# A change to a kernel

A Trainium2 kernel in Tile. Each change is traced through the code before it is run; then its result is given, and at the end why.

## The inputs

From the reference program:

~~~python
D_MODEL = 2048
BATCH = 1
SEQ = 256
DEPTH = 4
N_MIXERS = 3
EPS = 1e-6
A_GROUPS = ((128, 1), (512, 4), (2048, 16))
A_N_GROUPS = 3
A_HEADS_PER_GROUP = 8
A_HEAD_DIM = 128
A_WIDTH = A_HEADS_PER_GROUP * A_HEAD_DIM
A_QKV_COLS = 3 * A_N_GROUPS * A_WIDTH
A_IN_COLS = A_QKV_COLS + A_WIDTH
A_ROT_DIM = A_HEAD_DIM // 4
A_ROPE_THETA = 500000.0
A_BLOCK = 128
B_WIDTH = D_MODEL
B_CONV_WIDTH = 31
B_IN_COLS = 3 * B_WIDTH
C_QK_DIM = 256
C_HEADS = D_MODEL // C_QK_DIM
C_V_DIM = 2 * C_QK_DIM
C_QK_WIDTH = C_HEADS * C_QK_DIM
C_V_WIDTH = C_HEADS * C_V_DIM
C_IN_COLS = 2 * C_QK_WIDTH + 2 * C_V_WIDTH
C_CHUNK = 128
C_ROPE_THETA = 10000.0
N_A = (DEPTH + 2) // 3
N_B = (DEPTH + 1) // 3
N_C = DEPTH // 3
kernel_name = "hybrid_dilated_conv_retention_trunk"
_drawn_inputs = setup_inputs
def setup_inputs(seed: int = 0) -> dict:
    key = jax.random.key(seed)
    ks = jax.random.split(key, 16)
    f32 = jnp.float32
    def dense(k, shape, fan_in):
        return jax.random.normal(k, shape, f32) * (fan_in ** -0.5)
    x = jax.random.normal(ks[0], (BATCH, SEQ, D_MODEL), f32)
    offset = jax.random.randint(ks[1], (BATCH, 1), 0, 4096, dtype=jnp.int32)
    positions = (jnp.arange(SEQ, dtype=jnp.int32)[None, :] + offset).astype(jnp.int32)
    norm_w = 1.0 + 0.02 * jax.random.normal(ks[2], (DEPTH, D_MODEL), f32)
    final_norm_w = 1.0 + 0.02 * jax.random.normal(ks[3], (D_MODEL,), f32)
    a_w_in = dense(ks[4], (N_A, D_MODEL, A_IN_COLS), D_MODEL)
    a_w_out = dense(ks[5], (N_A, A_WIDTH, D_MODEL), A_WIDTH)
    b_w_in = dense(ks[6], (N_B, D_MODEL, B_IN_COLS), D_MODEL)
    b_conv_w = dense(ks[7], (N_B, B_CONV_WIDTH, B_WIDTH), B_CONV_WIDTH)
    b_conv_b = 0.01 * jax.random.normal(ks[8], (N_B, B_WIDTH), f32)
    b_ln_w = 1.0 + 0.02 * jax.random.normal(ks[9], (N_B, B_WIDTH), f32)
    b_ln_b = 0.01 * jax.random.normal(ks[10], (N_B, B_WIDTH), f32)
    b_w_out = dense(ks[11], (N_B, B_WIDTH, D_MODEL), B_WIDTH)
    c_w_in = dense(ks[12], (N_C, D_MODEL, C_IN_COLS), D_MODEL)
    c_w_out = dense(ks[13], (N_C, C_V_WIDTH, D_MODEL), C_V_WIDTH)
    return {"x": x, "positions": positions, "norm_w": norm_w, "final_norm_w": final_norm_w,
            "a_w_in": a_w_in, "a_w_out": a_w_out,
            "b_w_in": b_w_in, "b_conv_w": b_conv_w, "b_conv_b": b_conv_b,
            "b_ln_w": b_ln_w, "b_ln_b": b_ln_b, "b_w_out": b_w_out,
            "c_w_in": c_w_in, "c_w_out": c_w_out}
def setup_inputs(seed=0):
    import zlib
    import numpy as np
    out = dict(_drawn_inputs(seed))
    spreads = {}
    factors = {'final_norm_w': 2.944, 'b_conv_b': 5.45, 'b_ln_w': 5.218, 'b_ln_b': 8.0}
    for name, (base, spread) in spreads.items():
        noise = np.random.default_rng([zlib.crc32(name.encode()), seed]).standard_normal(out[name].shape)
        drawn = base * np.exp(spread * noise) if base else spread * noise
        out[name] = __import__('jax').numpy.asarray(drawn.astype(out[name].dtype))
    for name, factor in factors.items():
        out[name] = (out[name] * factor).astype(out[name].dtype)
    return out
~~~

## The kernel

This version passes the check below. Parts that the changes do not touch are left out, as marked.

~~~python
import math
from collections import deque
from contextlib import ExitStack
import numpy as np
import concourse.bass as bass
from concourse import mybir
from concourse._compat import with_exitstack
F32 = mybir.dt.float32
F32R = mybir.dt.float32r
I32 = mybir.dt.int32
AF = mybir.ActivationFunctionType
OP = mybir.AluOpType
PSUM = bass.MemoryType.PSUM
D = 2048
S = 256
KT = D // 128
EPS = 1e-6
NEG = -1e30
A_GCOLS = 3072
A_QKV = 9216
TAPS = 31
BUD = 4.7
BUD2 = 5.5
LOV = 46
PAD = TAPS - 1
NH_C = 8
TWO_PI = 2.0 * math.pi
PI_LO = 3.1415925
CW1 = 6.28125
CW2 = float(np.float32(math.floor((TWO_PI - CW1) * 2.0 ** 17) / 2.0 ** 17))
CW3 = float(np.float32(TWO_PI - CW1 - CW2))
MAGIC = 12582912.0
class Piece:
    def __init__(self, src, kk, n, mm, after=None, before=None, lo="v", budget=3.0):
        self.src, self.kk, self.n = src, kk, n
        self.mm, self.after, self.before, self.lo, self.budget = mm, after, before, lo, budget
        self.prep = None
@with_exitstack
def tile_hybrid_trunk(ctx: ExitStack, tc, x, positions, norm_w, final_norm_w, a_w_in, a_w_out,
                      b_w_in, b_conv_w, b_conv_b, b_ln_w, b_ln_b, b_w_out, c_w_in, c_w_out,
                      ident_d, mask_d, decay_d, freq_d, out):
    nc = tc.nc
    T, V, A, G = nc.tensor, nc.vector, nc.scalar, nc.gpsimd
    glob = ctx.enter_context(tc.tile_pool(name="glob", bufs=1))
    wpool = ctx.enter_context(tc.tile_pool(name="w", bufs=3))
    psum = ctx.enter_context(tc.tile_pool(name="psum", bufs=1, space=PSUM))
    ctx.enter_context(tc.manual_schedule())
    def ps_acc():
        return psum.tile([128, 512], F32, name="ps_acc", tag="acc", bufs=4)
    def ps_s():
        return psum.tile([128, 512], F32, name="ps_s", tag="s", bufs=2)
    def ps_t():
        return psum.tile([128, 512], F32, name="ps_t", tag="t", bufs=2)
    ident = glob.tile([128, 128], F32, name="ident")
    ones = glob.tile([128, 128], F32, name="ones")
    eps = glob.tile([128, 1], F32, name="eps")
    masks = glob.tile([128, 768], F32, name="masks")
    nw = glob.tile([128, KT, 4], F32, name="nw")
    bw = glob.tile([128, KT, 34], F32, name="bw")
    ropeA = glob.tile([32, 2, S], F32, name="ropeA")
    ropeC = glob.tile([128, 2, S], F32, name="ropeC")
    rstd = glob.tile([128, S], F32, name="rstd")
    rstd_p = glob.tile([128, S], F32, name="rstd_p")
    rcol = glob.tile([128, 2], F32, name="rcol")
    ssq = glob.tile([128, 2, S], F32, name="ssq")
    freq = glob.tile([128, 4], F32, name="freq")
    X = [glob.tile([128, 2, S], F32, name=f"x{i}") for i in range(8)]
    XHL = [glob.tile([128, 2, 2, S], F32R, name=f"xhl{i}") for i in range(8)]
    side, slow, rare = deque(), deque(), deque()
    scope = {}
    def open_scope(name, ntmp=5):
        def f():
            scope["ntmp"] = ntmp
            flush()
            if "stack" in scope:
                scope["stack"].close()
            st = ExitStack()
            scope["stack"] = st
            scope["pool"] = st.enter_context(tc.tile_pool(name=name, bufs=1, reuse_waits="tile"))
        return f
    def lt(shape, dt, tag, bufs=1):
        return scope["pool"].tile(shape, dt, name=tag, tag=tag, bufs=bufs)
    def tmp(shape):
        return lt(shape, F32, "tmp", scope["ntmp"])
    def push(cost, fn, brk=False, front=False):
        (side.appendleft if front else side.append)((cost, fn, brk))
    def pop(budget, avail):
        done = False
        while side and avail > 0 and (side[0][0] <= budget or not done):
            c, fn, brk = side.popleft()
            fn()
            done = True
            budget -= c
            avail -= 1
            if brk:
                break
    def flush():
        while side or slow or rare:
            for q in (slow, rare):
                if q:
                    q.popleft()()
            if side:
                side.popleft()[1]()
    def mm_ws(np_, p, kts, hold, xs, nb=1):
        def f(wh, wl):
            if p == 0:
                hold["ps"] = [ps_acc() for _ in range(nb)]
            last = p == np_ - 1
            kk = len(kts)
            order = [(nt, i) for nt in range(2 * nb) for i in range(kk)]
            if hold.get("kouter") and p == 0:
                order = [(nt, i) for i in range(kk) for nt in range(2 * nb)]
            for nt, i in order:
                xh, xl = xs(kts[i])
                ps = hold["ps"][nt // 2][:, (nt % 2) * S:(nt % 2 + 1) * S]
                w_h = wh[:, i, nt * 128:(nt + 1) * 128]
                w_l = wl[:, i, nt * 128:(nt + 1) * 128]
                st = p == 0 and nt % 2 == 0 and i == 0
                T.matmul(ps, w_h, xh, start=st, stop=False, skip_group_check=True)
                T.matmul(ps, w_h, xl, start=False, stop=False, skip_group_check=True)
                T.matmul(ps, w_l, xh, start=False, stop=last and i == kk - 1, skip_group_check=True)
        return f
    def mm_xs2(np_, p, kts, hold, xs):
        def f(wh, wl):
            if p == 0:
                hold["ps"] = [ps_acc()]
            kk = len(kts)
            for t in range(2):
                for i in range(kk):
                    ps = hold["ps"][0][:, t * 256:(t + 1) * 256]
                    xh, xl = (v[:, t * 128:(t + 1) * 128] for v in xs(kts[i]))
                    T.matmul(ps, xh, wh[:, i, :], start=p == 0 and t == 0 and i == 0, stop=False,
                             skip_group_check=True)
                    T.matmul(ps, xh, wl[:, i, :], start=False, stop=False, skip_group_check=True)
                    T.matmul(ps, xl, wh[:, i, :], start=False, stop=p == np_ - 1 and i == kk - 1,
                             skip_group_check=True)
        return f
    def mm_xs(np_, p, kts, hold, xs):
        def f(wh, wl):
            if p == 0:
                hold["ps"] = [ps_acc(), ps_acc()]
            kk = len(kts)
            order = [(i, t) for i in range(kk) for t in range(2)]
            if p == np_ - 1:
                order = [(i, t) for t in range(2) for i in range(kk)]
            for i, t in order:
                ps = hold["ps"][t]
                xh, xl = (v[:, t * 128:(t + 1) * 128] for v in xs(kts[i]))
                T.matmul(ps, xh, wh[:, i, :], start=p == 0 and i == 0, stop=False)
                T.matmul(ps, xh, wl[:, i, :], start=False, stop=False)
                T.matmul(ps, xl, wh[:, i, :], start=False, stop=p == np_ - 1 and i == kk - 1)
        return f
    def x_of(kt):
        return XHL[kt // 2][:, kt % 2, 0], XHL[kt // 2][:, kt % 2, 1]
    pieces = []
    def wslab(w, kt0, kk, c0, n):
        return w[kt0 * 128:(kt0 + kk) * 128, c0:c0 + n].rearrange("(k p) n -> p k n", p=128)
    def chunk_ws(w, c0, nk, after, xs=x_of, kt0=0, before=None, lo=lambda p: "v", budget=3.0, hold=None,
                 mm=None):
        hold = {} if hold is None else hold
        mm = mm or mm_ws
        np_ = nk // 8
        for p in range(np_):
            kts = list(range(p * 8, p * 8 + 8))
            pieces.append(Piece(wslab(w, kt0 + p * 8, 8, c0, 256), 8, 256, mm(np_, p, kts, hold, xs),
                                after=(lambda: after(hold["ps"][0])) if p == np_ - 1 else None,
                                before=before if p == 0 else None, lo=lo(p), budget=budget))
    def group_ws(w, c0, nk, after, xs, before=None, budget=3.0, lo=lambda p: "v"):
        holds = [{}, {}]
        np_ = nk // 4
        for p in range(np_):
            kts = list(range(p * 4, p * 4 + 4))
            for e in range(2):
                def done(e=e):
                    for b in range(2):
                        after(c0 // 256 + 2 * e + b, holds[e]["ps"][b])
                pieces.append(Piece(wslab(w, p * 4, 4, c0 + e * 512, 512), 4, 512,
                                    mm_ws(np_, p, kts, holds[e], xs, nb=2),
                                    after=done if p == np_ - 1 else None,
                                    before=before if p == 0 and e == 0 else None, lo=lo(p), budget=budget))
    def defer_first(n0, s1, s2, last=1):
        pieces[n0 + last].prep = s1
        def f(after=pieces[n0 + last].after):
            s2()
            after()
        pieces[n0 + last].after = None
        pieces[n0 + last + 1].prep = f
    def chunk_xs(w, c0, nk, after, xs=x_of, before=None, budget=3.0):
        hold = {}
        np_ = nk // 4
        for p in range(np_):
            kts = list(range(p * 4, p * 4 + 4))
            pieces.append(Piece(wslab(w, p * 4, 4, c0, 512), 4, 512, mm_xs(np_, p, kts, hold, xs),
                                after=(lambda: after(hold["ps"])) if p == np_ - 1 else None,
                                before=before if p == 0 else None, budget=budget))
    def row2(r):
        return r[:, None, :].to_broadcast([128, 2, S])
    def v3(ap):
        return ap.rearrange("p (n t) -> p n t", n=2)
    def norm_stats(perm_in, want_perm, want_col):
        def s1():
            ps = ps_t()
            for j in range(2):
                T.matmul(ps[:, 0:S], ones, ssq[:, j], start=j == 0, stop=j == 1)
            dst = rstd_p if perm_in else rstd
            A.activation(dst, ps[:, 0:S], AF.Sqrt, bias=eps)
            V.reciprocal(dst, dst)
            if want_perm and not perm_in:
                V.tensor_copy(rstd_p.rearrange("p (a b m) -> p a b m", a=4, b=4),
                              rstd.rearrange("p (m b a) -> p a b m", b=4, a=4))
        def s2():
            src = rstd_p if want_perm else rstd
            ps = ps_t()
            for t in range(2):
                T.transpose(ps[:, t * 128:(t + 1) * 128], src[:, t * 128:(t + 1) * 128], ident)
            V.tensor_copy(rcol, ps[:, 0:S].rearrange("p (t q) -> p t q", t=2)[:, :, 0])
        return s1, (s2 if want_col else None)
    def accum_ssq(c, sq):
        if c == 0:
            G.tensor_copy(ssq, sq)
        else:
            G.tensor_tensor(ssq, ssq, sq, op=OP.add)
    late = {}
    def new_x(c, ps, layer, perm):
        V.tensor_tensor(X[c], v3(ps), X[c], op=OP.add)
        if layer is None:
            return
        w = [nw[:, 2 * c + j, layer:layer + 1] for j in range(2)]
        hold = {}
        def hi():
            if perm:
                xw = hold["xw"] = tmp([128, 2, S])
                for j in range(2):
                    A.activation(xw[:, j].rearrange("p (a b m) -> p a b m", a=4, b=4),
                                 X[c][:, j].rearrange("p (m b a) -> p a b m", b=4, a=4), AF.Copy, scale=w[j])
                A.activation(XHL[c][:, :, 0], xw, AF.Copy)
            else:
                for j in range(2):
                    A.activation(XHL[c][:, j, 0], X[c][:, j], AF.Copy, scale=w[j])
            hold["sq"] = tmp([128, 2, S])
            A.activation(hold["sq"], X[c], AF.Square)
        def lo():
            if perm:
                V.tensor_tensor(XHL[c][:, :, 1], hold["xw"], XHL[c][:, :, 0].bitcast(F32), op=OP.subtract)
            else:
                for j in range(2):
                    V.scalar_tensor_tensor(XHL[c][:, j, 1], X[c][:, j], w[j], XHL[c][:, j, 0].bitcast(F32),
                                           op0=OP.mult, op1=OP.subtract)
            accum_ssq(c, hold["sq"])
        def both(prev):
            if prev:
                prev()
            hi()
        prev = late.pop("lo", None)
        if c < 7:
            late["lo"] = lo
            slow.append(lambda: both(prev))
        else:
            while slow:
                slow.popleft()()
            both(prev)
            lo()
    def rope_tables(dst, P, pos, f, sgn):
        a = tmp([128, S])[:P]
        n = tmp([128, S])[:P]
        V.tensor_scalar(a, pos, f, None, op0=OP.mult)
        V.tensor_scalar(n, a, 1.0 / TWO_PI, MAGIC, op0=OP.mult, op1=OP.add)
        V.tensor_scalar(n, n, MAGIC, None, op0=OP.subtract)
        for c in (CW1, CW2, CW3):
            V.scalar_tensor_tensor(a, n, -c, a, op0=OP.mult, op1=OP.add)
        V.tensor_scalar(a, a, PI_LO, -PI_LO, op0=OP.min, op1=OP.max)
        A.activation(n, a, AF.Sin, scale=0.5)
        A.activation(dst[:, 1], a, AF.Sin)
        V.tensor_tensor(n, n, n, op=OP.mult)
# ... lines 275 to 277 left out
    def load_pos(perm):
        pi = lt([128, S], I32, "tmp", scope["ntmp"])
        A.dma_start(pi, bass.AP(tensor=positions.tensor, offset=positions.offset, ap=[[0, 128], [1, S]]))
        pf = tmp([128, S])
        if perm:
            V.tensor_copy(pf.rearrange("p (a b m) -> p a b m", a=4, b=4),
                          pi.rearrange("p (m b a) -> p a b m", b=4, a=4))
        else:
            V.tensor_copy(pf, pi)
        return pf
    tc_open = []
    def layer_a(L, wi, wo, first, next_layer, final):
        st = {}
        VT, QK, ZT, OT = {}, {}, {}, {}
        def enter():
            open_scope("start" if first else f"a{L}", 7)()
            if first:
                start()
        def start():
# ... lines 297 to 302 left out
            for c4 in range(4):
                for t in range(2):
                    for a in range(2):
                        src = bass.AP(tensor=x.tensor, offset=x.offset + (2 * t + a) * D + c4 * 512,
                                      ap=[[4 * D, 4], [16 * D, 16], [1, 512]])
                        nc.sync.dma_start(xin[c4][a * 64:(a + 1) * 64, t, :], src)
                if c4 < 3:
                    load(c4)
# ... lines 311 to 316 left out
            B_ = {}
            def prep(c4):
# ... lines 319 to 325 left out
                for c in (2 * c4, 2 * c4 + 1):
# ... lines 327 to 330 left out
                    for j in range(2):
                        w = nw[:, 2 * c + j, L:L + 1]
                        V.scalar_tensor_tensor(XHL[c][:, j, 1], p3[:, j], w, XHL[c][:, j, 0].bitcast(F32),
                                               op0=OP.mult, op1=OP.subtract)
            def keep(c4):
                for c in (2 * c4, 2 * c4 + 1):
                    p3 = v3(B_[c])
                    sq = tmp([128, 2, S])
                    A.activation(sq, B_[c], AF.Square)
                    accum_ssq(c, sq)
                    for j in range(2):
                        V.tensor_copy(X[c][:, j].rearrange("p (m b a) -> p a b m", b=4, a=4),
                                      p3[:, j].rearrange("p (a b m) -> p a b m", a=4, b=4))
# ... lines 344 to 365 left out
        def params():
            pos, par = {}, []
            for h in range(2):
# ... lines 369 to 374 left out
                par.append(t)
            def turn(h):
                ps = ps_t()
                for i in range(8):
                    T.transpose(ps[:, i * 34:(i + 1) * 34], par[h][:, i * 128:(i + 1) * 128], ident[:34, :34])
                V.tensor_copy(bw[:, h * 8:(h + 1) * 8], ps[:, 0:272].rearrange("p (k c) -> p k c", c=34))
# ... lines 381 to 387 left out
        def after_v(g, half):
            def f(ps):
                v = lt([128, 2, 512], F32, "v", 7)
                VT[g, half] = v
                A.activation(v[:, 0], ps[0], AF.Copy, scale=rcol[:, 0:1])
                V.tensor_scalar(v[:, 1], ps[1], rcol[:, 1:2], None, op0=OP.mult)
            return f
        def after_qk(g, w, hp):
            def f(ps):
                q = lt([128, 2, S], F32, "qk", 8)
                QK[g, w, hp] = q
                V.tensor_tensor(q, v3(ps), row2(rstd_p), op=OP.mult)
                sw = tmp([128, 2, S])[:32]
                V.stream_shuffle(sw, q[:32], [(i + 16) % 32 for i in range(32)])
                G.tensor_tensor(q[:32], q[:32], ropeA[:, 0:1].to_broadcast([32, 2, S]), op=OP.mult)
                G.tensor_tensor(sw, sw, ropeA[:, 1:2].to_broadcast([32, 2, S]), op=OP.mult)
                G.tensor_tensor(q[:32], q[:32], sw, op=OP.add)
            return f
        def attention(hp):
            units = [(h, qt) for h in range(2) for qt in range(2)]
            U = {}
            scale = 128.0 ** -0.5
            def scores(u):
# ... lines 411 to 428 left out
                U[u] = p
            def turn(u):
                p = U[u]
                ps = ps_t()
                for b in range(4):
                    T.transpose(ps[:, b * 128:(b + 1) * 128], p[:, b * 128:(b + 1) * 128], ident)
                pt = tmp([128, 512])
                A.activation(pt, ps, AF.Copy)
                U[u] = pt
            def values(u):
# ... lines 439 to 447 left out
                blocks = [(0, 0, g0), (0, 1, g0 + 128), (1, qt, g1), (2, qt, g1 + 128)]
                for n, (g, kt, b) in enumerate(blocks):
                    T.matmul(ps, VT[g, hd // 4][:, kt, cs], pt[:, b:b + 128], start=n == 0, stop=n == 3)
                A.activation(o[:, h, qt * 128:(qt + 1) * 128], ps, AF.Copy)
            for n in range(7):
                def group(n=n):
                    if n >= 3:
                        values(units[n - 3])
                    if 2 <= n < 6:
                        turn(units[n - 2])
                    if n < 4:
                        scores(units[n])
                push(2.9, group, brk=True)
        def after_gate(hp):
            def f(ps):
                g = lt([128, 2, S], F32, "g", 3)
                V.tensor_tensor(g, v3(ps), row2(rstd_p), op=OP.mult)
                def z():
                    A.activation(g, g, AF.Silu)
                    zf = tmp([128, 2, S])
                    for h in range(2):
                        V.tensor_tensor(zf[:, h].rearrange("p (m b a) -> p a b m", b=4, a=4),
                                        OT[hp, "o"][:, h].rearrange("p (a b m) -> p a b m", a=4, b=4),
                                        g[:, h].rearrange("p (a b m) -> p a b m", a=4, b=4), op=OP.mult)
                    z_ = lt([128, 2, 2, S], F32R, "v", 7)
                    ZT[hp] = z_
                    A.activation(z_[:, :, 0], zf, AF.Copy)
                    V.tensor_tensor(z_[:, :, 1], zf, z_[:, :, 0].bitcast(F32), op=OP.subtract)
                push(1.5, z, front=hp < 3)
            return f
        s1, s2 = norm_stats(first, True, True)
        n0 = len(pieces)
        for i, (half, g) in enumerate((h, g) for h in range(2) for g in range(3)):
            chunk_xs(wi, g * A_GCOLS + 2048 + half * 512, KT, after_v(g, half), before=enter if i == 0 else None)
        defer_first(n0, s1, s2, 3)
        def qk(hp):
            for g in range(3):
                for w in range(2):
                    af = after_qk(g, w, hp)
                    if g == 2 and w == 1:
                        def af(ps, af=af):
                            af(ps)
                            attention(hp)
                    chunk_ws(wi, g * A_GCOLS + w * 1024 + hp * 256, KT, af)
        def gate(hp):
            chunk_ws(wi, A_QKV + hp * 256, KT, after_gate(hp), budget=4.6)
        for hp in range(4):
            qk(hp)
        for hp in range(4):
            gate(hp)
        def z_of(kt):
            return ZT[kt // 2][:, kt % 2, 0], ZT[kt // 2][:, kt % 2, 1]
        if not final:
            for c in range(8):
                chunk_ws(wo, c * 256, 8, lambda ps, c=c: new_x(c, ps, next_layer, False), xs=z_of,
                         before=flush if c == 0 else None, hold={"kouter": c == 0})
            return
        fin = {}
        def turn_x(c):
            def f():
                ps = ps_t()
                for j in range(2):
                    for t in range(2):
                        T.transpose(ps[:, (j * 2 + t) * 128:(j * 2 + t + 1) * 128],
                                    X[c][:, j, t * 128:(t + 1) * 128], ident)
                A.activation(X[c], ps, AF.Copy)
            return f
        def prep():
            for c in range(8):
                push(1.5, turn_x(c))
        pieces[n0].prep = prep
        def evict(c, t, ps):
            y = fin["y", c, t] = lt([128, 512], F32, "qk", 8)
            for e in range(2):
                V.tensor_tensor(y[:, e * 256:(e + 1) * 256].rearrange("p (j f) -> p j f", j=2),
                                ps[:, e * 256:(e + 1) * 256].rearrange("p (j f) -> p j f", j=2),
                                X[2 * c + e][:, :, t * 128:(t + 1) * 128], op=OP.add)
            A.activation(tmp([128, 512]), y, AF.Square, accum_out=fin["s"][:, t, c:c + 1])
            if c < 3:
                G.tensor_tensor(y, y, fin["fw", c // 2][:, c % 2], op=OP.mult)
        def finish(t):
            r = lt([128, 2], F32, "yr", 2)
            V.tensor_reduce(r[:, 0:1], fin["s"][:, t], mybir.AxisListType.X, OP.add)
            A.activation(r[:, 1:2], r[:, 0:1], AF.Sqrt, bias=eps, scale=1.0 / D)
            V.reciprocal(r[:, 1:2], r[:, 1:2])
            for c in (0, 2, 1, 3):
# ... lines 534 to 536 left out
                elif c == 0:
                    A.activation(y, y, AF.Copy, scale=r[:, 1:2])
                else:
                    V.tensor_scalar(y, y, r[:, 1:2], None, op0=OP.mult)
                nc.sync.dma_start(out[0, t * 128:(t + 1) * 128, c * 512:(c + 1) * 512], y)
        def after_out(c):
            def f(ps):
                for t in range(2):
                    evict(c, t, ps[t])
                    if c == 3:
                        finish(t)
            return f
        def enter_out():
            flush()
            fin["s"] = lt([128, 2, 4], F32, "ys")
            A.activation(lt([128, 1], F32, "warm"), eps, AF.Sqrt)
            for e in range(2):
                fw = fin["fw", e] = lt([128, 2, 512], F32, "v", 7)
                nc.sync.dma_start(fw, bass.AP(tensor=final_norm_w.tensor, offset=final_norm_w.offset + e * 1024,
                                              ap=[[0, 128], [1, 1024]]))
        for c in range(4):
            chunk_xs(wo, c * 512, 8, after_out(c), xs=z_of, before=enter_out if c == 0 else None)
    def layer_b(L, wi, wo, next_layer):
        CT, GT, ZT = {}, {}, {}
        ln = {}
        HEAD = 4
        def tok(ps, t):
            return ps[:, t * 256:(t + 1) * 256]
        def turn(src, dst):
            ps = ps_acc()
            for j in range(2):
                for t in range(2):
                    T.transpose(ps[:, j * S + t * 128:j * S + (t + 1) * 128], src[:, t, j * 128:(j + 1) * 128], ident)
            A.activation(dst, v3(ps), AF.Copy)
        def after_glu(c):
            def f(ps):
                sg = lt([128, 2, 256], F32, "sg", 2)
                for t in range(2):
                    A.activation(sg[:, t], tok(ps, t), AF.Sigmoid, scale=rcol[:, t:t + 1])
                ln["sg", c] = sg
            return f
        def after_val(c):
            def f(ps):
                sg = ln.pop(("sg", c))
                def m_():
                    for t in range(2):
                        V.scalar_tensor_tensor(sg[:, t], tok(ps, t), rcol[:, t:t + 1], sg[:, t],
                                               op0=OP.mult, op1=OP.mult)
                def t_():
                    u = lt([128, 2, PAD + S], F32, "u", 4)
                    G.memset(u[:, :, 0:PAD], 0.0)
                    turn(sg, u[:, :, PAD:])
                    conv(c, u)
                if c == 0:
                    m_()
                else:
                    slow.append(m_)
                slow.append(t_)
            return f
        def conv(c, u):
            ct = lt([128, 2, S], F32, "big", 19)
            CT[c] = ct
            st = {}
            def taps(k):
                def f():
                    if k == 0:
                        st["ps"] = [(ps_t if c % 2 else ps_s)() for _ in range(2)]
                    acc = [b[:, 0:S] for b in st["ps"]]
                    for j in range(2):
                        w = bw[:, 2 * c + j, k:k + 1]
                        src = u[:, j, k:k + S]
                        if k == 0:
                            A.activation(acc[j], src, AF.Identity, bias=bw[:, 2 * c + j, 31:32], scale=w)
                        else:
                            V.scalar_tensor_tensor(ct[:, j] if k == TAPS - 1 else acc[j], src, w, acc[j],
                                                   op0=OP.mult, op1=OP.add)
                return f
            for k in range(TAPS):
                push(0.78 if k else 0.1, taps(k))
                if k == 16 and c > 0:
                    push(0.0, lambda: rare.append(lambda: moments(c - 1)))
            if c == 7:
                layernorm()
        def add_to(key, src):
            if key in ln:
                G.tensor_tensor(ln[key], ln[key], src, op=OP.add)
            else:
                ln[key] = lt([128, 2, S], F32, key)
                G.tensor_copy(ln[key], src)
        D = {}
        def sq1(c, eng=None):
            D[c] = tmp([128, 2, S])
            (eng or G).tensor_tensor(D[c], CT[c], row2(ln["shift"]), op=OP.subtract)
        def sq2(c):
            A.activation(D[c], D[c], AF.Square)
        def sq3(c):
            add_to("lsq", D.pop(c))
        def moments(c):
            add_to("lsum", CT[c])
            if c == HEAD - 1:
                def mean():
                    ps = ln["ps"] = ps_acc()
                    for j in range(2):
                        T.matmul(ps[:, 0:S], ones, ln["lsum"][:, j], start=j == 0, stop=j == 1)
                def keep():
                    ln["shift"] = lt([128, S], F32, "shift")
                    A.activation(ln["shift"], ln["ps"][:, 0:S], AF.Copy, scale=8.0 / HEAD)
                rare.append(mean)
                rare.append(keep)
                for k in range(HEAD + 2):
                    def stage(k=k):
                        if k >= 2:
                            sq3(k - 2)
                        if 1 <= k <= HEAD:
                            sq2(k - 1)
                        if k < HEAD:
                            sq1(k)
                    rare.append(stage)
            elif c >= HEAD:
                for fn in (sq1, sq2, sq3):
                    rare.append(lambda fn=fn: fn(c))
        def layernorm():
            def st1():
                while rare:
                    rare.popleft()()
                sq1(7, V)
                sq2(7)
            def st2():
                for key, last in (("lsum", CT[7]), ("lsq", D[7])):
                    ps = ln["p" + key] = ps_acc()
                    for n, src in enumerate((ln[key][:, 0], ln[key][:, 1], last[:, 0], last[:, 1])):
                        T.matmul(ps[:, 0:S], ones, src, start=n == 0, stop=n == 3)
            def st3():
                mu = ln["mu"] = lt([128, S], F32, "mu")
                A.activation(mu, ln["plsum"][:, 0:S], AF.Copy)
                d = tmp([128, S])
                V.tensor_tensor(d, mu, ln["shift"], op=OP.subtract)
                V.tensor_tensor(d, d, d, op=OP.mult)
                r = ln["r"] = lt([128, S], F32, "lr")
                V.tensor_tensor(r, ln["plsq"][:, 0:S], d, op=OP.subtract)
                V.tensor_scalar(r, r, 0.0, None, op0=OP.max)
                A.activation(r, r, AF.Sqrt, bias=eps)
                V.reciprocal(r, r)
            push(1.0, st1, brk=True)
            push(1.0, st2, brk=True)
            push(2.0, st3, brk=True)
            def n1(c):
                (V if c < 2 else G).tensor_tensor(CT[c], CT[c], row2(ln["mu"]), op=OP.subtract)
                V.tensor_tensor(CT[c], CT[c], row2(ln["r"]), op=OP.mult)
            def n2(c):
                for j in range(2):
                    kt = 2 * c + j
                    A.activation(CT[c][:, j], CT[c][:, j], AF.Silu, bias=bw[:, kt, 33:34],
                                 scale=bw[:, kt, 32:33])
            def n3(c):
                V.tensor_tensor(CT[c], CT[c], GT[c], op=OP.mult)
                zh, zl = (lt([128, 2, S], F32R, "big", 19) for _ in range(2))
                ZT[c] = (zh, zl)
                A.activation(zh, CT[c], AF.Copy)
            def n4(c):
                zh, zl = ZT[c]
                V.tensor_tensor(zl, CT[c], zh.bitcast(F32), op=OP.subtract)
            def group(n):
                def f():
                    if n >= 2:
                        n4(n - 2)
                    if 1 <= n < 9:
                        n3(n - 1)
                    if n < 8:
                        n1(n)
                        n2(n)
                    if n >= 2:
                        ln["z"] = n - 2
                return f
            for n in range(10):
                push(2.0, group(n))
        def after_gate(c):
            def f(ps):
                sg = lt([128, 2, 256], F32, "sg", 2)
                for t in range(2):
                    A.activation(sg[:, t], tok(ps, t), AF.Silu, scale=rcol[:, t:t + 1])
                def t_():
                    GT[c] = lt([128, 2, S], F32, "big", 19)
                    turn(sg, GT[c])
                slow.append(t_)
            return f
        s1, s2 = norm_stats(False, False, True)
        n0 = len(pieces)
        def lo(p):
            return "g" if 6 <= len(pieces) - n0 < LOV else "v"
        for c in range(8):
            chunk_ws(wi, 2048 + c * 256, KT, after_glu(c), before=open_scope(f"b{L}") if c == 0 else None,
                     lo=lo, budget=BUD, mm=mm_xs2)
            chunk_ws(wi, c * 256, KT, after_val(c), lo=lo, budget=BUD, mm=mm_xs2)
        defer_first(n0, s1, s2)
        for c in range(8):
            chunk_ws(wi, 4096 + c * 256, KT, after_gate(c), lo=lo, budget=BUD2, mm=mm_xs2)
        def z_of(kt):
            return ZT[kt // 2][0][:, kt % 2], ZT[kt // 2][1][:, kt % 2]
        def ready():
            while slow:
                slow.popleft()()
            while ln.get("z", -1) < 1:
                side.popleft()[1]()
        for g in range(2):
            group_ws(wo, g * 1024, KT, lambda c, ps: new_x(c, ps, next_layer, False), z_of,
                     before=ready if g == 0 else None, budget=5.0)
    def layer_c(L, wi, wo, next_layer):
        st, ZT = {}, {}
        def enter():
            open_scope(f"c{L}")()
            st["rope"] = lt([128, 2, S], F32, "rope")
        def fold():
            for i in range(2):
                V.tensor_tensor(st["rope"][:, i], ropeC[:, i], rstd, op=OP.mult)
        def after_qk(h, w):
            def f(ps):
                o = lt([128, 2, S], F32, "qk", 3)
                st[w, h] = o
                m1 = tmp([128, 2, S])
                m2 = tmp([128, 2, S])
                V.tensor_tensor(m1, v3(ps), st["rope"][:, 0:1].to_broadcast([128, 2, S]), op=OP.mult)
                V.tensor_tensor(m2, v3(ps), st["rope"][:, 1:2].to_broadcast([128, 2, S]), op=OP.mult)
                V.tensor_tensor(o[:, 0], m1[:, 0], m2[:, 1], op=OP.subtract)
                V.tensor_tensor(o[:, 1], m1[:, 1], m2[:, 0], op=OP.add)
                if w == 0:
                    dc = lt([128, 384], F32, "dec", 2)
                    A.dma_start(dc, decay_d[h])
                    st["d", h] = dc
            return f
        def split(x, shape, tag):
            hi, lo = lt(shape, F32R, tag + "h"), lt(shape, F32R, tag + "l")
            A.activation(hi, x, AF.Copy)
            V.tensor_tensor(lo, x, hi.bitcast(F32), op=OP.subtract)
            return hi, lo
        def after_v(h):
            def f(ps):
                v = lt([128, 2, 512], F32, "v")
                m = lt([128, 4], F32, "vm", 2)
                for t in range(2):
                    A.activation(v[:, t], ps[t], AF.Copy, scale=rcol[:, t:t + 1], accum_out=m[:, t:t + 1])
                V.tensor_scalar(m[:, 2:4], m[:, 0:2], 1.0 / 512, None, op0=OP.mult)
                for t in range(2):
                    V.tensor_scalar(v[:, t], v[:, t], m[:, 2 + t:3 + t], None, op0=OP.subtract)
                st["v", h] = v
                retention(h)
            return f
        def after_gate(h):
            def f(ps):
                g = st["g", h] = lt([128, 2, 512], F32, "g")
                for t in range(2):
                    A.activation(g[:, t], ps[t], AF.Silu, scale=rcol[:, t:t + 1])
                if h == 7:
                    gated(h)
            return f
        def retention(h):
            def r0():
                st["vs", h] = split(st.pop(("v", h)), [128, 2, 512], "v")
            def r1():
                q, k = st.pop((0, h)), st.pop((1, h))
                ps = ps_s()
                for d in range(2):
                    T.matmul(ps[:, 0:256], k[:, d, 0:128], q[:, d, :], start=d == 0, stop=d == 1,
                             skip_group_check=True)
                for d in range(2):
                    T.matmul(ps[:, 256:384], k[:, d, 128:256], q[:, d, 128:256], start=False, stop=d == 1,
                             skip_group_check=True)
                s_ = lt([128, 384], F32, "s")
                V.tensor_tensor(s_, ps[:, 0:384], st.pop(("d", h)), op=OP.mult)
                st["s", h] = split(s_, [128, 384], "s")
            def r2():
                (vh, vl), (sh, sl) = st.pop(("vs", h)), st.pop(("s", h))
                o = st["o", h] = [ps_t(), ps_t()]
                for t in range(2):
                    for j in range(t + 1):
                        c = j * 256 + (t - j) * 128
                        for n, (a, b) in enumerate(((sh, vh), (sh, vl), (sl, vh))):
                            T.matmul(o[t], a[:, c:c + 128], b[:, j], start=j == 0 and n == 0,
                                     stop=j == t and n == 2)
                r = st["r", h] = lt([128, 4], F32, "ro", 2)
                for t in range(2):
                    A.activation(tmp([128, 512]), o[t], AF.Square, accum_out=r[:, t:t + 1])
                A.activation(r[:, 2:4], r[:, 0:2], AF.Sqrt, bias=eps, scale=1.0 / 512)
                V.reciprocal(r[:, 2:4], r[:, 2:4])
            push(1.3, r0)
            push(2.5, r1, brk=True)
            push(2.9, r2, brk=True)
            if h < 7:
                gated(h)
        def gated(h):
            def r3():
                g, o, r = st["g", h], st.pop(("o", h)), st.pop(("r", h))
                for t in range(2):
                    V.scalar_tensor_tensor(g[:, t], o[t], r[:, 2 + t:3 + t], g[:, t], op0=OP.mult, op1=OP.mult)
            def r4():
                g = st.pop(("g", h))
                for half in range(2):
                    ps = ps_s()
                    for j in range(2):
                        for t in range(2):
                            c = half * 256 + j * 128
                            T.transpose(ps[:, j * S + t * 128:j * S + (t + 1) * 128], g[:, t, c:c + 128], ident)
                    z_ = ZT[2 * h + half] = lt([128, 2, 2, S], F32R, "z", 6)
                    A.activation(z_[:, :, 0], v3(ps), AF.Copy)
                    V.tensor_tensor(z_[:, :, 1], v3(ps), z_[:, :, 0].bitcast(F32), op=OP.subtract)
            push(2.5, r3, brk=True)
            push(2.5, r4, brk=True)
        s1, s2 = norm_stats(False, False, True)
        def head(h, before):
            chunk_ws(wi, h * 256, KT, after_qk(h, 0), before=before)
            chunk_ws(wi, 2048 + h * 256, KT, after_qk(h, 1))
            parts = [lambda: chunk_xs(wi, 8192 + h * 512, KT, after_gate(h)),
                     lambda: chunk_xs(wi, 4096 + h * 512, KT, after_v(h))]
            for f in parts if h < 7 else parts[::-1]:
                f()
        def outp(p):
            def z_of(kt):
                z = ZT[4 * p + kt // 2]
                return z[:, kt % 2, 0], z[:, kt % 2, 1]
            need = 4 * p + 3
            for c in range(8):
                nl = next_layer if p == 3 else None
                chunk_ws(wo, c * 256, 8, lambda ps, c=c, nl=nl: new_x(c, ps, nl, True), xs=z_of, kt0=8 * p,
                         before=(lambda: ensure(need)) if c == 0 else None, hold={"kouter": c == 0 and p == 3})
        def ensure(i):
            while i not in ZT:
                side.popleft()[1]()
# ... lines 864 to 874 left out
    N = len(pieces)
    raw, split = {}, {}
    def load(i):
        if i < N:
            p = pieces[i]
            raw[i] = wpool.tile([128, p.kk, p.n], F32, name="raw", tag="raw", bufs=3)
            nc.sync.dma_start(raw[i], p.src)
    def cut(i, parts=1):
        if i < N:
            p = pieces[i]
            wh = wpool.tile([128, p.kk, p.n], F32R, name="wh", tag="wh", bufs=3)
            wl = wpool.tile([128, p.kk, p.n], F32R, name="wl", tag="wl", bufs=3)
# ... lines 887 to 894 left out
    for i in range(N):
# ... lines 896 to 905 left out
        if p.prep:
            p.prep()
        avail, waiting = len(side), (len(slow), len(rare))
        if p.after:
            p.after()
        pop(p.budget, avail)
        for q, n in zip((slow, rare), waiting):
            if n and q:
                q.popleft()()
    flush()
    scope["stack"].close()
_INS = ["x", "positions", "norm_w", "final_norm_w", "a_w_in", "a_w_out", "b_w_in", "b_conv_w", "b_conv_b",
# ... lines 918 to 921 left out
    tok = (idx % 16) * 16 + ((idx // 16) % 4) * 4 + idx // 64
    dist = tok[:, None] - tok[None, :]
    def band(window, dil):
        return (dist >= 0) & (dist <= window) & (dist % dil == 0)
# ... lines 926 to 938 left out
    def inv(rot, theta):
        e = -np.arange(0, rot, 2, dtype=np.float32) / np.float32(rot)
        return np.power(theta, e.astype(np.float64)).astype(np.float32)
# ... lines 942 to 948 left out
def kernel(**inputs):
# ... lines 950 to 954 left out
    for name, a in [(n, inputs[n]) for n in _INS] + list(_constants().items()):
        a = np.ascontiguousarray(a)
        arrays[f"in_{name}_dram"] = a
        args.append(nc.dram_tensor(f"in_{name}_dram", a.shape, mybir.dt.from_np(a.dtype), kind="ExternalInput").ap())
    args.append(nc.dram_tensor("out_0_dram", (1, S, D), F32, kind="ExternalOutput").ap())
# ... lines 960 to 964 left out
~~~

## The check

Each version is built for the chip and then run in the instruction-level simulator with its race detector on. The run must end, and the outputs must be finite and agree with the reference within bounds. A version can fail by a data race, a semaphore race, a deadlock, NaN or inf, wrong values, a read of memory that it has not written, or a refusal by the build. The simulator fills memory that was never written with NaN and refuses most reads of bytes that still belong to an earlier tile. Tile gives a tile its slot at its first write; tiles of one tag take their slots in the order in which the code first writes them, while other ready work may be reordered; a deadlock over slots is found when the kernel is built.

## Change 1, to the kernel above

~~~diff
--- before.py
+++ after.py
@@ -22,6 +22,7 @@
 BUD = 4.7
 BUD2 = 5.5
 LOV = 46
+NARROW = 8
 PAD = TAPS - 1
 NH_C = 8
 TWO_PI = 2.0 * math.pi
@@ -185,14 +186,14 @@
             after()
         pieces[n0 + last].after = None
         pieces[n0 + last + 1].prep = f
-    def chunk_xs(w, c0, nk, after, xs=x_of, before=None, budget=3.0):
+    def chunk_xs(w, c0, nk, after, xs=x_of, before=None, lo=lambda p: "v", budget=3.0):
         hold = {}
         np_ = nk // 4
         for p in range(np_):
             kts = list(range(p * 4, p * 4 + 4))
             pieces.append(Piece(wslab(w, p * 4, 4, c0, 512), 4, 512, mm_xs(np_, p, kts, hold, xs),
                                 after=(lambda: after(hold["ps"])) if p == np_ - 1 else None,
-                                before=before if p == 0 else None, budget=budget))
+                                before=before if p == 0 else None, lo=lo(p), budget=budget))
     def row2(r):
         return r[:, None, :].to_broadcast([128, 2, S])
     def v3(ap):
@@ -561,40 +562,41 @@
         ln = {}
         HEAD = 4
         def tok(ps, t):
-            return ps[:, t * 256:(t + 1) * 256]
+            return ps[t] if isinstance(ps, list) else ps[:, t * 256:(t + 1) * 256]
         def turn(src, dst):
             ps = ps_acc()
             for j in range(2):
                 for t in range(2):
                     T.transpose(ps[:, j * S + t * 128:j * S + (t + 1) * 128], src[:, t, j * 128:(j + 1) * 128], ident)
             A.activation(dst, v3(ps), AF.Copy)
-        def after_glu(c):
+        def after_glu(c, n):
             def f(ps):
-                sg = lt([128, 2, 256], F32, "sg", 2)
+                sg = lt([128, 2, 512], F32, "sg", 2)[:, :, :256 * n]
                 for t in range(2):
                     A.activation(sg[:, t], tok(ps, t), AF.Sigmoid, scale=rcol[:, t:t + 1])
                 ln["sg", c] = sg
             return f
-        def after_val(c):
+        def after_val(c, n):
             def f(ps):
                 sg = ln.pop(("sg", c))
                 def m_():
                     for t in range(2):
                         V.scalar_tensor_tensor(sg[:, t], tok(ps, t), rcol[:, t:t + 1], sg[:, t],
                                                op0=OP.mult, op1=OP.mult)
-                def t_():
-                    u = lt([128, 2, PAD + S], F32, "u", 4)
+                def t_(e):
+                    u = lt([128, 2, PAD + S], F32, "u", 5)
                     G.memset(u[:, :, 0:PAD], 0.0)
-                    turn(sg, u[:, :, PAD:])
-                    conv(c, u)
+                    turn(sg[:, :, e * 256:(e + 1) * 256], u[:, :, PAD:])
+                    conv(c + e, u)
                 if c == 0:
                     m_()
                 else:
                     slow.append(m_)
-                slow.append(t_)
+                for e in range(n):
+                    slow.append(lambda e=e: t_(e))
             return f
         def conv(c, u):
-            ct = lt([128, 2, S], F32, "big", 19)
+            ct = lt([128, 2, S], F32, "big", 18)
             CT[c] = ct
             st = {}
             def taps(k):
@@ -690,7 +692,7 @@
                                  scale=bw[:, kt, 32:33])
             def n3(c):
                 V.tensor_tensor(CT[c], CT[c], GT[c], op=OP.mult)
-                zh, zl = (lt([128, 2, S], F32R, "big", 19) for _ in range(2))
+                zh, zl = (lt([128, 2, S], F32R, "big", 18) for _ in range(2))
                 ZT[c] = (zh, zl)
                 A.activation(zh, CT[c], AF.Copy)
             def n4(c):
@@ -712,25 +714,29 @@
                 push(2.0, group(n))
         def after_gate(c):
             def f(ps):
-                sg = lt([128, 2, 256], F32, "sg", 2)
-                for t in range(2):
-                    A.activation(sg[:, t], tok(ps, t), AF.Silu, scale=rcol[:, t:t + 1])
-                def t_():
-                    GT[c] = lt([128, 2, S], F32, "big", 19)
-                    turn(sg, GT[c])
-                slow.append(t_)
+                sg = lt([128, 2, 512], F32, "sg", 2)
+                for t in range(2):
+                    A.activation(sg[:, t], ps[t], AF.Silu, scale=rcol[:, t:t + 1])
+                def t_(e):
+                    GT[c + e] = lt([128, 2, S], F32, "big", 18)
+                    turn(sg[:, :, e * 256:(e + 1) * 256], GT[c + e])
+                for e in range(2):
+                    slow.append(lambda e=e: t_(e))
             return f
         s1, s2 = norm_stats(False, False, True)
         n0 = len(pieces)
         def lo(p):
             return "g" if 6 <= len(pieces) - n0 < LOV else "v"
-        for c in range(8):
-            chunk_ws(wi, 2048 + c * 256, KT, after_glu(c), before=open_scope(f"b{L}") if c == 0 else None,
+        for c in range(NARROW):
+            chunk_ws(wi, 2048 + c * 256, KT, after_glu(c, 1), before=open_scope(f"b{L}") if c == 0 else None,
                      lo=lo, budget=BUD, mm=mm_xs2)
-            chunk_ws(wi, c * 256, KT, after_val(c), lo=lo, budget=BUD, mm=mm_xs2)
+            chunk_ws(wi, c * 256, KT, after_val(c, 1), lo=lo, budget=BUD, mm=mm_xs2)
         defer_first(n0, s1, s2)
-        for c in range(8):
-            chunk_ws(wi, 4096 + c * 256, KT, after_gate(c), lo=lo, budget=BUD2, mm=mm_xs2)
+        for c in range(NARROW, 8, 2):
+            chunk_xs(wi, 2048 + c * 256, KT, after_glu(c, 2), lo=lo, budget=BUD)
+            chunk_xs(wi, c * 256, KT, after_val(c, 2), lo=lo, budget=BUD)
+        for c in range(0, 8, 2):
+            chunk_xs(wi, 4096 + c * 256, KT, after_gate(c), lo=lo, budget=BUD2)
         def z_of(kt):
             return ZT[kt // 2][0][:, kt % 2], ZT[kt // 2][1][:, kt % 2]
         def ready():
~~~

### Trace

1. The diff, hunk by hunk.
- `NARROW = 8` is a new constant.
- `chunk_xs` gains `lo`, passed to `Piece`.
- `tok` accepts a list of PSUM tiles.
- `after_glu`/`after_val` take `n`; tag "sg" grows to [128, 2, 512] with 2 bufs; "u" goes from 4 to 5 bufs; `t_` takes `e`.
- Tag "big" goes from 19 to 18 in `conv`, `n3` and the gate.
- `after_gate` handles two chunks: `ps[t]` is 512 wide, and two `t_` entries go on `slow`.
- Piece lists: glu/val stay on `mm_xs2` for c in 0..7; the loop `range(NARROW, 8, 2)` is new; gates use `chunk_xs`, so two "acc" tiles per chunk in place of one.

2. Is the wide glu/val path live? `range(8, 8, 2)` is empty, so `n` is always 1. Then `sg` is a [:, :, :256] view, `sg[:, :, 0:256]` is all of it, and `conv(c + 0, u)` is as before. `tok` receives a single tile and takes its second branch. `defer_first(n0, s1, s2)` still edits pieces n0+1 and n0+2, the glu 0 end and the val 0 start. Closed.

3. Piece count. Glu/val: 16 chunks × 2 = 32 pieces. Gates: 4 chunks × (16 // 4) = 16 pieces, formerly 8 × 2 = 16. So layer B's input projection stays at pieces 0 to 47 and `LOV = 46` covers the same index range. A piece is 4 × 512 against 8 × 256, the same 8192 bytes of "raw", "wh" and "wl".

4. Gate indices. For c = 0, 2, 4, 6, columns 4096 + c*256 to +512 are loaded, and `sg[:, t]` is 512 wide. `t_(e)` turns columns e*256..e*256+256 into `GT[c + e]`. `e=e` is bound by the lambda, and `c` by the call to `after_gate(c)`. All eight GT entries are produced. The scale `rcol[:, t:t + 1]` is per token, which fits token-on-partition output. Values are right.

5. Space, per partition. Printed glob tiles: about 63,900 (X 16,384, XHL 32,768, the rest about 14,750). Weights: 9 × 8192 = 73,728. Scope b: sg 8192, u 5 × 2288 = 11,440, big 18 × 2048 = 36,864, tmp 10,240, lsum and lsq 4096, shift, mu and lr 3072; sum 73,904. Total about 211,550 against about 208 KiB, the usable figure the Trainium skill's SBUF page gives. Padding adds around a hundred bytes. It fits on the printed tiles, with about 1.1 KiB left.

6. Do 18 "big" slots suffice? CT 8 + GT 8 = 16. Group 1 writes zh0 (17th). Group 2 runs `n4(0)`, writing zl0 (18th), after which CT[0] is dead; GT[0] died in `n3(0)`. `n3(1)` writes zh1 into one freed slot and `n4(1)` writes zl1 into the other. Each later group frees one GT and one CT before the next pair is needed. Closed by `n4(n - 2)` standing before `n3(n - 1)`.

7. "sg" with 2 bufs: gate chunk c's sg is read by two turns, popped in the two pieces after its `after`; the next gate sg comes four pieces after. Closed. "u" with one more slot only relaxes its wait.

8. "acc" has 4 slots. Users in layer B: the current chunk, `turn`, `mean`, and `st2`, which opens two:
`ps = ln["p" + key] = ps_acc()` for lsum and lsq. Those two are read only in `st3`, pushed separately, and `push(1.0, st2, brk=True)` ends the pop. So between st2 and st3 two slots stay live. The current gate chunk now holds two more through its four pieces (`hold["ps"] = [ps_acc(), ps_acc()]`, released by the Silu reads in `after`). That makes 4. Can a `turn` fall between st2 and st3? The queue must be counted.

9. Count of taps. `val(0)`'s `after` runs at piece 3 and its `t_` is popped at piece 4 (`waiting` is taken before `after`), so conv 0 is queued after piece 4. For c ≥ 1, `m_` pops at piece 4c+4 and `t_` at 4c+5. At budget 4.7 a piece pops six taps (6 × 0.78 = 4.68; with a 0.1 tap, five others leave 0.70, still six in all). Supply check: by the end of piece 9, 30 of conv 0's 31 taps are gone and conv 1 arrives; later backlog only grows. From piece 5 to piece 31: 27 × 6 = 162 taps. At 5.5 a gate piece pops seven (5.46; with a 0.1 tap 4.78, leaving 0.72). Conv 7 is queued at piece 33, long before it is needed. End of 43: 162 + 12 × 7 = 246 of 248. The zero-cost entries take no budget.

10. Piece 44: two taps cost 1.56, 3.94 remains, so `st1` (1.0) pops and breaks. Piece 45: `st2` pops and breaks. Piece 46: `st3`.

11. Slow queue. Gate chunks occupy pieces 32–35, 36–39, 40–43 and 44–47. The third chunk's `after` at 43 appends `t_(0)` and `t_(1)`; `slow` was empty, so nothing pops at 43. Piece 44 pops `t_(0)`; piece 45 pops `t_(1)`, after `pop` has run `st2`.

12. So at piece 45 the order is: chunk 4's matmuls (both its acc tiles first written at piece 44, p == 0, still accumulating to piece 47), st2's writes to two more, then `turn`'s `ps = ps_acc()`, a fifth live tile in four slots. The transposes on TensorE wait for a slot. The slots of plsum and plsq free only by `A.activation(mu, ln["plsum"]...)` and the V read of plsq in st3, which the code issues at piece 46. ScalarE must first get past `A.activation(dst, v3(ps), AF.Copy)` of this very turn, which waits on the blocked transposes. The chunk's own slots free only after TensorE matmuls of pieces 46 and 47, queued behind the transposes. `tc.manual_schedule()` keeps code order, so the waits form a cycle.

13. Comparison: formerly a gate chunk held one acc tile, so 1 + 2 + 1 = 4 fitted at the same moment. Earlier, `mean` adds one live tile near piece 28, where the current chunk holds one and a turn one: 3, safe. In `ready`, turns run after the last Silu reads, also safe.

14. Remaining: GT use. Groups begin at piece 47 at the earliest, needing GT[0] there, present since piece 36; `ready` drains `slow` before later groups. No missing key.

15. Weighing: values and space close on the printed lines. The slot cycle of step 12 follows from fixed Python counts, not from timing; the only doubt is whether the scheduler may lift st3's reads over the turn, or an unseen loop line shifts the count. The forecast is a deadlock over "acc" slots, found at build.

Verdict before the run: it deadlocks (chance of passing: 13 in 100).

### Result

The version deadlocked.

~~~text
DeadlockException: Deadlock detected!
Tile ps_acc_8164 (needed by I-8165, InstMatmult from kernel.py::570) is waiting for a slot of tag 'acc' of pool 'psum' (bufs=4); all of that tag's slots are held by ps_acc_8070, ps_acc_8071, ps_acc_8153, ps_acc_8158.
Tile raw_8198 (needed by I-8199, InstDMACopy from kernel.py::887) is waiting for a slot of tag 'raw' (without tag= or offset=, a tile's tag is its name) of pool 'w' (bufs=3); all of that tag's slots are held by raw_8049, raw_8100, raw_8151.
If the tiles on a line above must be live at the same time, raise bufs= for their tag or give some of them another tag.
  line 966, in kernel: with _tile.TileContext(nc) as tc:
~~~

## Trying a fix

Step 12 found this: `ps_acc_8164` is the turn's fifth tile; `ps_acc_8070`, `ps_acc_8071` fit the gate chunk and `ps_acc_8153`, `ps_acc_8158` st2. The `raw_8198` line likely follows. St2 needs slots outside "acc"; both "s" slots are idle once conv 6 ends.

~~~diff
--- before.py
+++ after.py
@@ -666,5 +666,5 @@
             def st2():
                 for key, last in (("lsum", CT[7]), ("lsq", D[7])):
-                    ps = ln["p" + key] = ps_acc()
+                    ps = ln["p" + key] = ps_s()
                     for n, src in enumerate((ln[key][:, 0], ln[key][:, 1], last[:, 0], last[:, 1])):
                         T.matmul(ps[:, 0:S], ones, src, start=n == 0, stop=n == 3)
~~~

At piece 45 "acc" then holds the gate chunk's two tiles and one turn. The two sums take the "s" slots, last held by conv 6, whose taps all precede st2 in `side`; st3 reads them before any later user of "s". `mean` is a single tile, read by `keep`, and fits. No PSUM is added. Remaining doubts are the 18 "big" slots, whose recount peaks within the limit, and the narrow SBUF margin of step 5. Chance of passing: 88 in 100.

The patched version passed the check.

The pass confirms that moving the two `st2` tiles to the "s" slots removes the cycle, and the forecast's doubts about "big" and space did not come true; the patched version was not run on a chip. It cures the fault, keeps the whole change and adds no wait to the turns. It gives up both "s" slots until `st3` reads them. Reading the sums inside `st2` would be another place to mend.

## Why change 1 failed

The rule is the message's: a tile waits until a slot of its tag is free. The code's `bufs=4` and `tc.manual_schedule()` supply the rest. Before the change the turns' timing protected these lines: with gate chunks of two pieces each, no turn fell between `st2` and `st3`, and a chunk held one tile.

On a chip. The build stops while the instructions are being ordered, so no program exists and nothing reaches a chip.

The trace in hindsight. Steps 8 to 12 decided it: two chunk tiles, two `st2` tiles and a turn at piece 45. The piece and tap counts hold on recount.

Step 13 is false: "formerly a gate chunk held one acc tile, so 1 + 2 + 1 = 4 fitted at the same moment". With two-piece gate chunks the turn appended at piece 43 ran at 44. The one appended at 45 ran at 46, after `st3` popped. So at most three tiles were held between `st2` and `st3`. Step 13's count for `mean` is also off, though its "safe" holds: `mean` pops at piece 30 and `keep` at 31, no turn pops at either, and two tiles are held, not three.

Step 6 is off in one count, "Group 1 writes zh0 (17th)". Groups 0 and 1 both pop at piece 47, before the last gate chunk's two turns, which `ready` drains. So zh0 is the 15th "big" tile, and GT[6] and GT[7] are the 16th and 17th. The peak stays within the 18 slots.

The result settles step 15's doubt: `st3`'s reads were not lifted over the turn. Step 5's space total counts printed tiles only, but the patched version, which adds no SBUF tile, passed.

To carry over. When a change makes code hold more tiles of one tag, or moves the point at which deferred work runs, recount the tag's live tiles at each point where other work runs between a tile's write and its last read, such as between `st2` and `st3`.
